# A change to a kernel

A Trainium2 kernel in Tile. Each change is traced through the code before it is run; then its result is given, and at the end why.

## The inputs

From the reference program:

~~~python
D_MODEL = 1024
BATCH = 1
SEQ = 512
DEPTH = 2
GRID_W = 64
CTX_LEN = 256
Q_BLOCK = 128
HEAD_DIM = 64
ROPE_BASE = 10000.0
EPS = 1e-6
D_MIX = D_MODEL
GROUP_WIDTH = D_MIX // 4
D_FF = 4 * D_MODEL
SSD_HEAD_DIM = 64
SSD_HEADS = GROUP_WIDTH // SSD_HEAD_DIM
SSD_INNER = SSD_HEADS * SSD_HEAD_DIM
SSD_GROUPS = 2
SSD_STATE = 64
SSD_CONV = 3
SSD_CHUNK = 128
SSD_CONV_CH = SSD_INNER + 2 * SSD_GROUPS * SSD_STATE
SSD_COLS = SSD_INNER + SSD_CONV_CH + 2 * SSD_HEADS
DIFF_V_DIM = HEAD_DIM
DIFF_HEADS = GROUP_WIDTH // DIFF_V_DIM
DIFF_QK_DIM = DIFF_V_DIM // 2
DIFF_WIDTH = DIFF_HEADS * DIFF_V_DIM
DIFF_COLS = 4 * DIFF_HEADS * DIFF_QK_DIM + DIFF_HEADS * DIFF_V_DIM
GQA_HEADS = GROUP_WIDTH // HEAD_DIM
GQA_KV_HEADS = GQA_HEADS // 2
GQA_COLS = (GQA_HEADS + 2 * GQA_KV_HEADS) * HEAD_DIM
MLA_V_DIM = HEAD_DIM
MLA_HEADS = GROUP_WIDTH // MLA_V_DIM
MLA_NOPE = HEAD_DIM
MLA_ROPE = HEAD_DIM // 2
MLA_Q_LORA = 3 * GROUP_WIDTH // 4
MLA_KV_LORA = GROUP_WIDTH // 2
~~~

The reference program's inputs, by name, type and shape:

~~~text
x: float32 [1, 512, 1024]
c: float32 [1, 1024]
ctx: float32 [1, 256, 1024]
c_ctx: float32 [1024]
mod_w: float32 [2, 1024, 6144]
mod_b: float32 [2, 6144]
norm1_g: float32 [2, 1024]
norm2_g: float32 [2, 1024]
w_in: float32 [2, 1024, 2408]
ssd_conv_w: float32 [2, 512, 3]
ssd_conv_b: float32 [2, 512]
ssd_dt_bias: float32 [2, 2, 4]
ssd_a_log: float32 [2, 2, 4]
ssd_d: float32 [2, 2, 4]
ssd_norm_g: float32 [2, 256]
diff_lambda: float32 [2, 4, 32]
diff_norm_g: float32 [2, 64]
gqa_q_norm: float32 [2, 64]
gqa_k_norm: float32 [2, 64]
mla_q_norm: float32 [2, 192]
mla_kv_norm: float32 [2, 128]
mla_w_uq: float32 [2, 192, 384]
mla_w_ukv: float32 [2, 128, 512]
w_out: float32 [2, 1024, 1024]
mlp_w1: float32 [2, 1024, 4096]
mlp_w2: float32 [2, 4096, 1024]
final_norm_g: float32 [1024]
~~~

## The kernel

This version passes the check below. Parts that the changes do not touch are left out, as marked.

~~~python
import math
from contextlib import ExitStack
import numpy as np
import concourse.bass as bass
import concourse.tile as tile
from concourse import mybir
from concourse.masks import make_identity
from concourse._compat import with_exitstack
F32 = mybir.dt.float32
F32R = mybir.dt.float32r
AF = mybir.ActivationFunctionType
ALU = mybir.AluOpType
AX = mybir.AxisListType
PSUM = bass.MemoryType.PSUM
DRAM = bass.MemoryType.DRAM
P = 128
D = 1024
KT = 8
NX = 512
NC = 256
NT = NX + NC
DEPTH = 2
DFF = 4096
EPS = 1e-6
HALF_SWAP = [(i + 16) % 32 for i in range(32)]
C_Z, C_XS, C_B, C_C, C_DT = 0, 256, 512, 640, 768
C_DQ, C_DK, C_DV = 776, 1032, 1288
C_GQ, C_GK, C_GV = 1544, 1800, 1928
C_CQ, C_CKV, C_KR = 2056, 2248, 2376
def _r(c, n=P):
    return np.arange(c, c + n)
_gq = _r(C_GQ, 256).reshape(4, 2, 32)
_gk = _r(C_GK, P).reshape(2, 2, 32)
TILES = {
# ... lines 35 to 40 left out
T_COLS = np.concatenate([_r(C_DV, 256), _r(C_GV)])
# ... lines 42 to 45 left out
T_SIZE = _o
MSH1, MSC1, MG1, MSH2, MSC2, MG2 = 0, 8, 16, 24, 32, 40
V_MODB, V_N1, V_N2, V_FIN, V_CONVB, V_CONVW, V_SSDG, V_KVG, V_QG, V_DIFFG, V_GQA, V_GK, V_DTB, V_AL, V_DS, V_LAM = (
    0, 48, 56, 64, 72, 76, 88, 90, 91, 93, 94, 96, 97, 105, 113, 117)
V_N = V_LAM + 128
SCRATCH = 1024
# ... lines 52 to 54 left out
    def __init__(self, tc):
        self.tc = tc
        self.live, self.n, self.now = [], 0, 0.0
    def add(self, gen, weight=1.0, ahead=0):
        self.live.append([self.now, self.n, gen, weight, ahead])
        self.n += 1
    def run(self):
        while self.live:
            self.live.sort(key=lambda e: e[:2])
            held = []
            for e in self.live:
                self.now = e[0]
                try:
                    if e[4]:
                        with self.tc.high_priority(e[4]):
                            c = next(e[2])
                    else:
                        c = next(e[2])
                except StopIteration:
                    self.live.remove(e)
                    break
                if c is not None:
                    for x in held:
                        x[0] = max(x[0], e[0])
                    e[0] += c * e[3]
                    break
                held.append(e)
            else:
                raise RuntimeError("weave: no track can go on")
def scaled(gen, w):
    for c in gen:
        yield c if c is None else c * w
def run(gen):
    for c in gen:
        assert c is not None
@with_exitstack
def hybrid_block_kernel(ctx: ExitStack, tc: tile.TileContext, a: dict, out: bass.AP, dbg=None):
    nc = tc.nc
    nc.scalar.preload_act_table_set("natural_log_exp_and_others")
    sb = ctx.enter_context(tc.tile_pool(name="sb", bufs=1))
    pp = ctx.enter_context(tc.tile_pool(name="pp", bufs=1, space=PSUM))
    dp = ctx.enter_context(tc.tile_pool(name="dp", bufs=1, space=DRAM))
    NL, NSM, NP, NWR, NWS, NSD = 43, 4, 6, 7, 4, 3
    TUNE = (
        dict(hop=1.633, hop_d=9.275, w_p=0.938, w_m=4.686, w_o=0.7, w_s=0.95, w_d=1.963, w_g=1.21, w_l=0.702, a_a=-25, a_s=-82, a_p=-72, a_o=-51, a_m=-58),
        dict(hop=2.894, hop_d=6.212, w_p=1.214, w_m=7.847, w_o=1.39, w_s=1.636, w_d=1.655, w_g=1.927, w_l=1.838, a_a=70, a_s=-46, a_p=-79, a_o=-62, a_m=-36),
    )
    K = Ctx()
    K.hop = 1.4
    NT_ = 24
    LAG_D, LAG_P = 2, 2
    NSC = 2
    GAP = 8
    UP_MODS = (1, 2, 3, 4)
    DN_MODS = ((1, 1, 2, 1, 2, 1, 2, 1), (1, 1, 2, 1, 2, 1, 2, 1), (1, 1, 2, 1, 2, 1, 2, 1), (2, 2, 2, 2, 2, 2, 2, 2))
    ORD0 = "gk ga gb cqx z0 xs0 xs1 cq0 b c z1 ckv".split()
    ORD1 = "gk ga gb z0 b xs1 cqx xs0 z1 c cq0 ckv".split()
    AT, AT_M = (2, 8), (0, 4)
    def const(name, shape, dt=F32):
        return sb.tile(shape, dt, name=name, tag=name, bufs=1)
    def unit(name, shape=(P, NT), dt=F32):
        return sb.tile(list(shape), dt, name=name, tag="unit", bufs=NL)
    def pair(name):
        return [unit(f"{name}h", dt=F32R), unit(f"{name}l", dt=F32R)]
    def sm(name, shape=(P, NT), dt=F32):
        return sb.tile(list(shape), dt, name=name, tag="sm", bufs=NSM)
    def sc(name, n):
        return sb.tile([P, n], F32, name=name, tag="sc", bufs=NSC)
    def sd(name, shape):
        return sb.tile(list(shape), F32, name=name, tag="sd", bufs=NSD)
    def pt(name, shape=(P, NT), dt=F32):
        return sb.tile(list(shape), dt, name=name, tag="pt", bufs=NP)
    def tiny(name, n):
        return sb.tile([P, n], F32, name=name, tag="tiny", bufs=NT_)
    def mid(name, n, bufs):
        return sb.tile([P, n], F32, name=name, tag=f"mid{n}", bufs=bufs)
    def ps_s(name):
        return pp.tile([P, 1024], F32, name=name, tag="S", bufs=2)
    def ps_t(name):
        return pp.tile([P, 512], F32, name=name, tag="g", bufs=4)
    def ps_v(name):
        return pp.tile([P, 512], F32, name=name, tag="g", bufs=4)
    def ps_o(name):
        return pp.tile([P, 512], F32, name=name, tag="g", bufs=4)
    def ps_g(name):
        return pp.tile([P, 512], F32, name=name, tag="g", bufs=4)
    def ps_r(name):
        return pp.tile([P, 512], F32, name=name, tag="g", bufs=4)
    act = nc.scalar.activation
    tt = nc.vector.tensor_tensor
    ts = nc.vector.tensor_scalar
    stt = nc.vector.scalar_tensor_tensor
    gtt = nc.gpsimd.tensor_tensor
    gts = nc.gpsimd.tensor_scalar
    mm = nc.tensor.matmul
    ld = nc.sync.dma_start
    def f(ap):
        return ap.bitcast(F32)
    XS = slice(0, NX)
    CS = slice(NX, NT)
    ALL = slice(0, P)
    par = const("par", [P, DEPTH * V_N + 2 * KT])
    ld(par, a["par"])
    h = []
    for k in range(KT):
        hk = unit(f"h0_{k}")
        ld(hk, a["xT"][:, k])
        h.append(hk)
    ident = const("ident", [P, P])
    make_identity(nc, ident)
    ones = const("ones", [P, P])
    nc.gpsimd.memset(ones, 1.0)
    epsT = const("epsT", [P, 1])
    nc.gpsimd.memset(epsT, EPS)
    sel = const("sel", [P, 2])
    tt(out=sel, in0=ident[:, 0:2], in1=ident[:, 32:34], op=ALU.add)
    tt(out=sel, in0=sel, in1=ident[:, 64:66], op=ALU.add)
    tt(out=sel, in0=sel, in1=ident[:, 96:98], op=ALU.add)
    cc = par[:, DEPTH * V_N :]
    cden = mid("cden", 2 * KT, 1)
    ts(cden, cc, -80.0, None, op0=ALU.max)
    act(cden, cden, AF.Exp, scale=-1.0)
    ts(cden, cden, 1.0, None, op0=ALU.add)
    nc.vector.reciprocal(cden, cden)
    sil = sd("sil", (P, KT, 32))
    nc.gpsimd.memset(sil, 0.0)
    tt(out=sil[:, :, 0:2], in0=cc.rearrange("p (k s) -> p k s", s=2), in1=cden.rearrange("p (k s) -> p k s", s=2),
       op=ALU.mult)
    modT = const("modT", [P, DEPTH, 48, 2])
    lay = [Ctx() for _ in range(DEPTH)]
    for l in range(DEPTH):
        lay[l].v = par[:, l * V_N : (l + 1) * V_N]
        lay[l].mod = modT[:, l]
    def col(ap, i):
        return ap[:, i : i + 1]
    mws = {}
    def mod_dma(i):
        for j in range(2):
            for k0 in range(0, KT, 3):
                n = min(3, KT - k0)
                w = (pt if i % 2 else unit)(f"mw{i}_{j}_{k0}", (P, 3, 256))
                ld(w[:, 0:n], a["mod0"][i, j, :, k0 : k0 + n])
                mws[i, j, k0] = w
    def mod_load(i):
        po = ps_o(f"pm{i}")
        for j in range(2):
            for k0 in range(0, KT, 3):
                n = min(3, KT - k0)
                w = mws.pop((i, j, k0))
                for k in range(k0, k0 + n):
                    g = k % 4
                    mm(po[32 * g : 32 * g + 32, 256 * j : 256 * j + 256], sil[:, k], w[:, k - k0], start=k < 4, stop=k >= 4)
        m = sd(f"ms{i}", (P, 512))
        act(m, po, AF.Copy)
        return m
    def mod_done(i, m):
        pq = ps_o(f"pn{i}")
        for j in range(4):
            mm(pq[:, 2 * j : 2 * j + 2], m[:, P * j : P * j + P], sel, start=True, stop=True)
        tt(out=modT[:, 0, 0:16].rearrange("p (a k) s -> p a k s", a=2)[:, :, 2 * i : 2 * i + 2],
           in0=pq[:, 0:8].rearrange("p (a k s) -> p a k s", a=2, s=2),
           in1=lay[0].v[:, V_MODB : V_MODB + 16].rearrange("p (a k) -> p a k", a=2)[:, :, 2 * i : 2 * i + 2].unsqueeze(3)
           .to_broadcast([P, 2, 2, 2]), op=ALU.add)
    cb = const("cb", [P, 2, D])
    def spread_cond():
        for s in range(2):
            for i in range(2):
                po = ps_g(f"pcb{s}{i}")
                for k in range(4):
                    mm(po[:, P * k : P * k + P], sil[:, 4 * i + k, s : s + 1].to_broadcast([P, P]), ident, start=True, stop=True)
                act(cb[:, s, 512 * i : 512 * i + 512], po, AF.Copy)
    junk = const("junk", [P, 512], mybir.dt.bfloat16)
    def mod_block(l, c):
        L = lay[l]
        n = 2 if l + 1 < DEPTH or c < MG1 else 1
        m = tiny(f"ma{l}_{c}", 4)
        for i in range(2):
            w = sb.tile([P, 512], F32, name=f"mv{l}_{c}_{i}", tag="wr", bufs=NWR)
            half = slice(512 * i, 512 * i + 512)
            ld(w, a["modw"][l, c, :, half])
            for s in range(n):
                stt(out=junk, in0=w, scalar=1.0, in1=cb[:, s, half], op0=ALU.mult, op1=ALU.mult,
                    accum_out=m[:, 2 * i + s : 2 * i + s + 1])
        stt(out=L.mod[:, c, 0:n], in0=m[:, 0:n], scalar=col(L.v, V_MODB + c), in1=m[:, 2 : 2 + n], op0=ALU.add, op1=ALU.add)
    LO0 = nc.gpsimd.scalar_tensor_tensor
    LOP = ()
    def mod_gain(l, which, k0, k1):
        L = lay[l]
        off, voff = (MSC1, V_N1) if which == 1 else (MSC2, V_N2)
        key = f"gs{l}_{which}"
        if not hasattr(L, key):
            setattr(L, key, const(key, [P, KT, 2]))
        g = getattr(L, key)
        n = 2 if which == 1 or l + 1 < DEPTH else 1
        stt(out=g[:, k0:k1, 0:n], in0=L.mod[:, off + k0 : off + k1, 0:n], scalar=1.0,
            in1=L.v[:, voff + k0 : voff + k1].unsqueeze(2).to_broadcast([P, k1 - k0, n]), op0=ALU.add, op1=ALU.mult)
        return g
    def rstd(name, srcs, parts, r):
        for i, s in enumerate(parts):
            ps = ps_r(f"{name}_ms{i}")[:, 0 : s.stop - s.start]
            for j, (x, w) in enumerate(srcs):
                mm(ps, w, x[:, s], start=j == 0, stop=j == len(srcs) - 1)
            yield K.hop
            yield from rstd_of(f"{name}_q{i}", ps, r, s)
    def rstd_of(name, ps, r, s):
        q = sm(name)
        act(r[:, s], ps, AF.Ln, bias=epsT)
        act(r[:, s], r[:, s], AF.Exp, scale=-0.5)
        act(q[:, s], r[:, s], AF.Square, scale=math.sqrt(0.5))
        yield K.hop
        stt(out=q[:, s], in0=ps, scalar=EPS, in1=q[:, s], op0=ALU.add, op1=ALU.mult)
        stt(out=r[:, s], in0=q[:, s], scalar=1.5, in1=r[:, s], op0=ALU.subtract, op1=ALU.mult, reverse0=True)
    def split(hi, lo, src, sub=tt):
        act(hi, src, AF.Copy)
        sub(out=lo, in0=src, in1=f(hi), op=ALU.subtract)
    def weights(name, src, m, sub=tt):
        if not isinstance(src, list):
            n = src.shape[1] // 2
            src = [src[:, 0:n], src[:, n : 2 * n]]
        ws = []
        for i, x in enumerate(src):
            w = sb.tile([P, x.shape[1]], F32, name=f"{name}_{i}", tag="wr", bufs=NWR)
            ld(w, x)
            ws.append(w)
        yield
        out = []
        for i, w in enumerate(ws):
            n = w.shape[1]
            s = sb.tile([P, 2, n], F32R, name=f"{name}s{i}", tag="ws", bufs=NWS)
            split(s[:, 0], s[:, 1], w, sub)
            out += [(s[:, 0, k * m : k * m + m], s[:, 1, k * m : k * m + m]) for k in range(n // m)]
            if i == 0:
                yield
        return out
    def gemm(outs, w, xs):
        n = len(w)
        for k in range(n):
            r = w[k][0].shape[0]
            for wi, xi in ((0, 0), (0, 1), (1, 0)):
                for o, t in outs:
                    mm(o, w[k][wi], xs[k][xi][0:r, t], start=k == 0 and wi == 0 and xi == 0, stop=k == n - 1 and wi == 1)
            yield sum(t.stop - t.start for _, t in outs) * 3 / 2400.0
    def big_gemm(name, w, xs, toks, evac, m=P):
        ps = ps_s(name)
        b = toks[0].start
        yield from gemm([(ps[0:m, t.start - b : t.stop - b], t) for t in toks], w, xs)
        evac(ps[0:m, 0 : toks[-1].stop - b], slice(b, toks[-1].stop))
    def side_gemm(name, w, xs, toks, evac, m=P):
        for i, t in enumerate(toks):
            ps = ps_g(f"{name}_{i}")
            yield from gemm([(ps[0:m, 0 : t.stop - t.start], t)], w, xs)
            evac(ps[0:m, 0 : t.stop - t.start], t)
    late = []
    def flush():
        while late:
            run(late.pop(0))
    def flush_to(n):
        while len(late) > n:
            run(late.pop(0))
    def pump(gap):
        beat[0] += 1
        if late and beat[0] % gap == 0:
            try:
                next(late[0])
            except StopIteration:
                late.pop(0)
# ... lines 321 to 324 left out
        def go():
            try:
                next(nxt)
            except StopIteration as e:
                got.append(e.value)
        for i, (_, use) in enumerate(jobs):
# ... lines 331 to 346 left out
    def norm_stats(name, acc, s):
        r = sm(f"{name}_r")
        run(rstd(name, [(acc, ones)], [s], r))
        return r
    def norm_apply(name, rb, h, gain, shift, si, s, xn, ks=range(KT), lo_of=stt):
        n = s.stop - s.start
        for k in ks:
            t = sm(f"{name}_t{k}")
            hi, lo = xn[k][0][:, s], xn[k][1][:, s]
            stt(out=t[:, 0:n], in0=h[k][:, s], scalar=gain[:, k, si : si + 1], in1=rb[:, s], op0=ALU.mult, op1=ALU.mult)
            act(hi, t[:, 0:n], AF.Identity, bias=shift[:, k, si : si + 1])
            lo_of(out=lo, in0=t[:, 0:n], scalar=shift[:, k, si : si + 1], in1=f(hi), op0=ALU.add, op1=ALU.subtract)
    def norm_part(name, h, acc, gain, shift, si, s, xn):
        rb = norm_stats(name, acc, s)
        yield 0
        for k in range(KT):
            norm_apply(name, rb, h, gain, shift, si, s, xn, [k])
            yield 0
    def squares(name, acc, k, h, s, add=gtt):
        if k == 0:
            act(acc[:, s], h[:, s], AF.Square, scale=1.0 / 32)
            return
        q = sm(name)
        act(q[:, s], h[:, s], AF.Square, scale=1.0 / 32)
        (tt if k == KT - 1 else add)(out=acc[:, s], in0=acc[:, s], in1=q[:, s], op=ALU.add)
    def sigmoid_of(t):
        act(t, t, AF.Exp, scale=-1.0)
        act(t, t, AF.Ln, bias=1.0)
        act(t, t, AF.Exp, scale=-1.0)
    def v_weights(l, q):
        return weights(f"wv{l}_{q}", a["wv"][l, :, q], 384, gtt if l == 0 else tt)
    wv = [v_weights(0, q) for q in range(4)]
# ... lines 379 to 386 left out
        tt(out=q[0], in0=q[0], in1=q[1], op=ALU.add)
# ... lines 388 to 391 left out
    def xn_start(i):
# ... lines 393 to 395 left out
        for k in (2 * i, 2 * i + 1):
            t = sm(f"n1_0_t{k}")
            for si, s in ((0, XS), (1, CS)):
                stt(out=t[:, s], in0=h[k][:, s], scalar=g[:, k, si : si + 1], in1=rb[:, s], op0=ALU.mult, op1=ALU.mult)
            for si, s in ((0, XS), (1, CS)):
                act(xn[k][0][:, s], t[:, s], AF.Identity, bias=sh[:, k, si : si + 1])
            late.append((k, t))
        for k, t in late:
            for si, s in ((0, XS), (1, CS)):
                (LO0 if si in LOP else stt)(out=xn[k][1][:, s], in0=t[:, s], scalar=sh[:, k, si : si + 1], in1=f(xn[k][0][:, s]),
                    op0=ALU.add, op1=ALU.subtract)
    def v_start(l):
        lay[l].dv = [unit(f"dv{l}_{i}", (P, 3, 256)) for i in range(2)]
        lay[l].gv = unit(f"gv{l}", (P, 6, P))
        big = [ps_s(f"pv{l}_{i}") for i in range(2)]
        return [big[0][:, 0:384], big[0][:, 512:896], big[1][:, 0:384], big[1][:, 512:896],
                ps_t(f"pva{l}")[:, 0:384], ps_t(f"pvb{l}")[:, 0:384]]
    def v_step(l, vps, w, xn, k):
        for t in range(6):
            for wi, xi in ((0, 0), (1, 0), (0, 1)):
                mm(vps[t], xn[k][xi][:, P * t : P * t + P], w[k % 2][wi],
                   start=k == 0 and wi == 0 and xi == 0, stop=k == KT - 1 and xi == 1)
            yield 0.49
        if k == KT - 1:
            for t in range(6):
                act(lay[l].dv[t // 3][:, t % 3], vps[t][:, 0:256], AF.Copy)
                nc.vector.tensor_copy(lay[l].gv[:, t], vps[t][:, 256:384])
    def value_of(gen):
        while True:
            try:
                next(gen)
            except StopIteration as e:
                return e.value
    with tc.manual_schedule(engines={mybir.EngineType.PE, mybir.EngineType.Activation, mybir.EngineType.DVE}):
        for i, s in enumerate((XS, CS)):
            run(rstd_of(f"n1_0_q{i}", psq[i], rb, s))
        ws = [value_of(wv[0])]
        mod_done(0, mod_load(0))
        xn_start(0)
        ws.append(value_of(wv[1]))
        m = mod_load(1)
        mod_dma(3)
        next(wv[3])
        vps = v_start(0)
        for q in range(4):
            run(v_step(0, vps, ws[q], xn, 2 * q))
            if q < 3:
                mod_done(q + 1, m)
                xn_start(q + 1)
            if q < 2:
                ws.append(value_of(wv[q + 2]))
            run(v_step(0, vps, ws[q], xn, 2 * q + 1))
            if q < 2:
                m = mod_load(q + 2)
    spread_cond()
    tri = const("tri", [P, 2, P])
    neg = const("neg", [P, 2, P])
    for d in range(2):
        s_ = 1 if d == 0 else -1
        nc.gpsimd.affine_select(out=tri[:, d], in_=ones, compare_op=ALU.is_ge, fill=0.0, base=0,
                                pattern=[[s_, P]], channel_multiplier=-s_)
    ts(neg, tri, 1.0, 1e30, op0=ALU.subtract, op1=ALU.mult)
    heads = const("heads", [P, 3, P])
    nc.gpsimd.memset(heads, 0.0)
    for i in range(2):
        nc.gpsimd.memset(heads[64 * i : 64 * i + 64, 0, 64 * i : 64 * i + 64], 1.0)
    for i in range(4):
        nc.gpsimd.memset(heads[32 * i : 32 * i + 32, 1, 32 * i : 32 * i + 32], 1.0)
        for j in range(2):
            c0 = 32 * (i % 2) + 64 * j
            nc.gpsimd.memset(heads[32 * i : 32 * i + 32, 2, c0 : c0 + 32], 1.0)
    B64, B32, B2 = heads[:, 0], heads[:, 1], heads[:, 2]
    rope = const("rope", [P, 2, NX])
    ld(rope, a["rope"][:, 0:2])
    C32, S32 = rope[:, 0], rope[:, 1]
    for l in range(DEPTH):
        L = lay[l]
        L.lam_init = 0.8 - 0.6 * math.exp(-0.3 * l)
        L.dg = const(f"dg{l}", [P, 1])
        ts(L.dg, col(L.v, V_DIFFG), 1.0 - L.lam_init, None, op0=ALU.mult)
        L.gq = const(f"gq{l}", [P, 2])
        ts(L.gq, L.v[:, V_GQA : V_GQA + 2], 0.125, None, op0=ALU.mult)
        L.an = const(f"an{l}", [P, 8])
        act(L.an, L.v[:, V_AL : V_AL + 8], AF.Exp)
        ts(L.an, L.an, -1.0, None, op0=ALU.mult)
        L.ds = const(f"ds{l}", [P, 2])
        tt(out=L.ds, in0=L.v[:, V_DS : V_DS + 2], in1=L.v[:, V_DS + 2 : V_DS + 4], op=ALU.add)
        lp = L.v[:, V_LAM : V_LAM + 128].rearrange("p (u v c) -> p u v c", u=2, v=2)
        lpr = mid(f"lpr{l}", 64, 1).rearrange("p (u c) -> p u c", u=2)
        tt(out=lpr, in0=lp[:, :, 0], in1=lp[:, :, 1], op=ALU.mult)
        ls = tiny(f"ls{l}", 2)
        nc.vector.tensor_reduce(out=ls, in_=lpr, axis=AX.X, op=ALU.add)
        act(ls, ls, AF.Exp)
        L.nlam = const(f"nlam{l}", [P, 1])
        tt(out=L.nlam, in0=ls[:, 1:2], in1=ls[:, 0:1], op=ALU.subtract)
        ts(L.nlam, L.nlam, -L.lam_init, None, op0=ALU.add)
    def rope32(x, rows, name):
        sh = sm(name)
        nc.vector.stream_shuffle(sh[rows, XS], x[rows, XS], HALF_SWAP)
        tt(out=x[rows, XS], in0=x[rows, XS], in1=C32[rows], op=ALU.mult)
        yield K.hop
        gtt(out=sh[rows, XS], in0=sh[rows, XS], in1=S32[rows], op=ALU.mult)
        yield K.hop
        tt(out=x[rows, XS], in0=x[rows, XS], in1=sh[rows, XS], op=ALU.add)
    hd = dp.tile([KT, P, NX], F32, name="hd", tag="hd", bufs=1)
    def mixers(l, xn, yd, h, ys):
        L = lay[l]
        K.__dict__.update(TUNE[l])
        full = l < DEPTH - 1
        TQ = 6 if full else 4
        NQ = NT if full else NX
        BOTH = [XS, CS]
        QT = BOTH if full else [XS]
        raw = {}
        done = set()
        wv = Weave(tc)
        def win(name):
            m = len(TILES[name])
            return weights(f"w{name}{l}", a["win"][l, :, T_OFF[name] : T_OFF[name] + KT * m], m, gtt)
        def keep(name, scale=1.0):
            def evac(ps, s):
                if name not in raw:
                    raw[name] = unit(f"{name}{l}")
                act(raw[name][0 : ps.shape[0], s], ps, AF.Copy, scale=scale)
            return evac
        def proj(name, toks, evac, how, after=None):
            def use(w):
                yield from how(f"p{name}{l}", w, xn, toks, evac, len(TILES[name]))
                if after:
                    wv.add(after(), K.w_p, K.a_p)
            return (lambda: win(name), use)
        def v_jobs():
            vps = []
            def use(w, q):
                if q == 0:
                    flush()
                    vps.extend(v_start(l))
                for k in (2 * q, 2 * q + 1):
                    yield from v_step(l, vps, w, xn, k)
            return [(lambda q=q: v_weights(l, q), lambda w, q=q: use(w, q)) for q in range(4)]
        dst = {}
        def stack(d, hl, r, pat, n):
            for b, s in enumerate(pat):
                ld(f(d[32 * b : 32 * b + 32, 0:n]), f(hl[s][32 * r : 32 * r + 32, 0:n]))
# ... lines 540 to 554 left out
        def scores(name, passes, t):
            u = Unit()
            u.name, u.t = name, t
            u.k0, u.n = (0, NT) if t < 4 else (NX, NC)
            u.ps = ps_s(f"{name}_s")
            cuts = [(0, 512), (512, 768)] if u.n == NT else [(0, 256)]
            for i, (q, k) in enumerate(passes):
                for b, e_ in cuts:
                    mm(u.ps[:, b:e_], q[:, P * t : P * t + P], k[:, u.k0 + b : u.k0 + e_], start=i == 0, stop=i == len(passes) - 1)
            return u
        def maxed(u):
            u.m = tiny(f"{u.name}_m", 3)
            nc.vector.tensor_reduce(out=u.m[:, 0:1], in_=u.ps[:, 0 : u.n], axis=AX.X, op=ALU.max, negate=True)
        def exped(u):
            u.p = pt(f"{u.name}_p")[:, 0 : u.n]
            act(u.p, u.ps[:, 0 : u.n], AF.Exp, bias=u.m[:, 0:1], accum_out=u.m[:, 1:2])
        def inverse(u):
            u.r = u.m[:, 2:3]
            nc.vector.reciprocal(u.r, u.m[:, 1:2])
        def transposed(u):
            u.pt = pt(f"{u.name}_pt")
            for b in range(0, u.n, 384):
                n = min(384, u.n - b)
                ps = ps_t(f"{u.name}_t{b}")
                for i in range(0, n, P):
                    nc.tensor.transpose(ps[:, i : i + P], u.p[:, b + i : b + i + P], ident)
                act(u.pt[:, b : b + n], ps[:, 0:n], AF.Copy)
        def pv(us, vcols):
            u = us[0]
            o = ps_v(f"{u.name}_o")
            n = u.n // P
            for i in range(n):
                for hh in range(2):
                    mm(o[64 * hh : 64 * hh + 64, 0:P], vcols(hh, u.k0 // P + i), us[hh].pt[:, P * i : P * i + P],
                       start=i == 0, stop=i == n - 1)
            return o[:, 0:P]
        def attend(begin, rest, middle, vcols, store, s_cost, lag=1):
# ... lines 592 to 594 left out
            for i in range(n + lag + 1):
# ... lines 596 to 604 left out
                d = i - lag - 1
                if d >= 0 and d % 2 == 1:
                    store(us[d].t, pv(us[d - 1 : d + 1], vcols))
                    yield us[d].n * 0.0032
        def finish(i, yo):
            ld(yd[i, :, 0:NQ], yo[:, 0:NQ])
            yield K.hop_d
            done.add(f"y{i}")
        def diff_attn(j):
            while ("d", j) not in done:
                yield None
            yo = unit(f"yo{l}_{j}")
            def begin(t, hh):
                a, b = [scores(f"d{l}_{j}_{t}_{hh}_{m}", [(dst["dq", j, hh, m], dst["dk", j, hh, m])], t) for m in range(2)]
                a.b = b
                maxed(a)
                return a
            def rest(a):
                b, n = a.b, a.n
                exped(a)
                maxed(b)
                exped(b)
                inverse(a)
                gtt(out=a.p, in0=a.p, in1=a.r.to_broadcast([P, n]), op=ALU.mult)
            def middle(a):
                b = a.b
                inverse(b)
                ts(b.r, b.r, L.nlam, None, op0=ALU.mult)
                stt(out=a.p, in0=b.p, scalar=b.r, in1=a.p, op0=ALU.mult, op1=ALU.add)
            def vcols(hh, kt):
                return L.dv[kt // 3][:, kt % 3, 64 * (2 * j + hh) : 64 * (2 * j + hh) + 64]
            def store(t, o):
                nc.vector.tensor_copy(yo[:, P * t : P * t + P], o)
            yield from attend(begin, rest, middle, vcols, store, 0.00084, LAG_D)
            def post():
                q, r = sm(f"dsq{l}_{j}"), sm(f"dr{l}_{j}")
                act(q[:, 0:NQ], yo[:, 0:NQ], AF.Square, scale=0.125)
                yield K.hop
                yield from rstd(f"dn{l}_{j}", [(q, B64)], QT, r)
                stt(out=yo[:, 0:NQ], in0=yo[:, 0:NQ], scalar=L.dg, in1=r[:, 0:NQ], op0=ALU.mult, op1=ALU.mult)
                yield from finish(2 + j, yo)
            wv.add(post(), K.w_p, K.a_p)
        def plain_attn(name, j, jobs, vcols, kout, flag, s_cost):
            while flag not in done:
                yield None
            yo = unit(f"y{name}{l}_{j}")
            def begin(t, hh):
                u = scores(f"{name}{l}_{j}_{t}_{hh}", jobs()[2 * j + hh], t)
                maxed(u)
                return u
            def middle(u):
                inverse(u)
                ts(u.p, u.p, u.r, None, op0=ALU.mult)
            def store(t, o):
                act(yo[:, P * t : P * t + P], o, AF.Copy)
            yield from attend(begin, exped, middle, lambda hh, kt: vcols(2 * j + hh, kt), store, s_cost, LAG_P)
            if kout == 4:
                wv.add(finish(kout + j, yo), K.w_p)
            else:
                split_y(kout + j, yo)
        def gnorm(name, xs_, w, count, gains, parts):
            n = parts[-1].stop
            sqs, r = [], sm(f"{name}_r")
            for i, (m, x) in enumerate(xs_):
                q = sm(f"{name}_s{i}")
                act(q[0:m, 0:n], x[0:m, 0:n], AF.Square, scale=count ** -0.5)
                sqs.append((q[0:m], w[0:m]))
            yield K.hop
            yield from rstd(name, sqs, parts, r)
            for (m, x), g in zip(xs_, gains):
                stt(out=x[0:m, 0:n], in0=x[0:m, 0:n], scalar=g[0:m], in1=r[0:m, 0:n], op0=ALU.mult, op1=ALU.mult)
        gks, gqs = [], []
        def gqa_k():
            x = raw["gk"]
            L.r64 = [unit(f"r64{l}_{i}", (P, NX)) for i in range(2)]
            for i in range(2):
                ld(L.r64[i], a["rope"][:, 2 + i])
            C64, S64 = L.r64
            yield from gnorm(f"gkn{l}", [(P, x)], B2, 64, [col(L.v, V_GK)], BOTH)
# ... lines 684 to 734 left out
        def mla_prep():
# ... lines 736 to 753 left out
            for k, m in ((0, P), (1, 64)):
                wu = sb.tile([P, 384], F32, name=f"wu{l}_{k}", tag="wr", bufs=NWR)
                ld(wu[0:m], a["wuq"][l, P * k : P * k + m])
                wus.append(sb.tile([P, 2, 384], F32R, name=f"wus{l}_{k}", tag="ws", bufs=NWS))
                split(wus[k][0:m, 0], wus[k][0:m, 1], wu[0:m])
            wk = sb.tile([P, 512], F32, name=f"wk{l}", tag="wr", bufs=NWR)
            ld(wk, a["wukv"][l])
            wks = sb.tile([P, 2, 512], F32R, name=f"wks{l}", tag="ws", bufs=NWS)
# ... lines 762 to 770 left out
            def wsl(o, n):
                return [tuple(wus[k][0:m, i, o : o + n] for i in range(2)) for k, m in ((0, P), (1, 64))]
            msc = 96.0 ** -0.5
            qr = sm(f"qr{l}")
            def ev(ps, s):
                act(qr[:, s], ps, AF.Copy, scale=msc)
# ... lines 777 to 786 left out
                def evq(ps, s):
                    for hh in range(2):
                        src = ps[64 * hh : 64 * hh + 64]
                        hi, lo = qs[hh][0][0:64, s], qs[hh][1][0:64, s]
                        act(hi, src, AF.Copy, scale=msc)
                        stt(out=lo, in0=src, scalar=msc, in1=f(hi), op0=ALU.mult, op1=ALU.subtract)
                def evk(ps, s):
                    for hh in range(2):
                        split(ks[hh][0][0:64, s], ks[hh][1][0:64, s], ps[64 * hh : 64 * hh + 64])
# ... lines 796 to 807 left out
        S = Ctx()
# ... lines 809 to 878 left out
        def silu_z(name):
            def evac(ps, s):
                if name not in raw:
                    raw[name] = unit(f"sz{name}{l}")
                t = sc(f"zt{name}{l}_{s.start}", s.stop - s.start)
                ts(t, ps, -80.0, None, op0=ALU.max)
                sigmoid_of(t)
                tt(out=raw[name][:, s], in0=ps, in1=t, op=ALU.mult)
            return evac
# ... lines 888 to 940 left out
        def ssd_chunk(t):
# ... lines 942 to 947 left out
            for d in range(2):
# ... lines 949 to 956 left out
                for hh in range(4):
                    stt(out=ee[:, hh], in0=pe[:, P * hh : P * hh + P], scalar=S.nb[:, d, t, hh : hh + 1], in1=neg[:, d],
                        op0=ALU.add, op1=ALU.add)
                act(ee, ee, AF.Exp)
                e_.append(ee)
                yield K.hop
            gtt(out=e_[0], in0=e_[0], in1=e_[1], op=ALU.add)
            yield K.hop
            for g in range(2):
                r = slice(64 * g, 64 * g + 64)
                pg = ps_o(f"pg{l}_{t}_{g}")
                mm(pg[:, 0:P], bm[r, tk], cmx[r, tk], start=True, stop=True)
                tt(out=e_[0][:, 2 * g : 2 * g + 2], in0=e_[0][:, 2 * g : 2 * g + 2],
                   in1=pg[:, 0:P].unsqueeze(1).to_broadcast([P, 2, P]), op=ALU.mult)
                gtt(out=ea[:, 2 * g : 2 * g + 2], in0=ea[:, 2 * g : 2 * g + 2],
                    in1=S.cd[g][:, tk].unsqueeze(1).to_broadcast([P, 2, P]), op=ALU.mult)
            yield K.hop
            py = ps_o(f"py{l}_{t}")
            for j in range(2):
                o = py[:, P * j : P * j + P]
                for hh in range(2):
                    hd_ = 2 * j + hh
                    mm(o[64 * hh : 64 * hh + 64], xtm[:, 64 * hd_ : 64 * hd_ + 64], e_[0][:, hd_], start=True, stop=False)
                for hh in range(2):
                    hd_ = 2 * j + hh
                    mm(o[64 * hh : 64 * hh + 64], hs[:, 64 * hd_ : 64 * hd_ + 64], ea[:, hd_], start=False, stop=True)
                stt(out=xs_[j][:, tk], in0=xs_[j][:, tk], scalar=L.ds[:, j : j + 1], in1=o, op0=ALU.mult, op1=ALU.add)
            yield 1.3
        def ready(j):
            if ("dk", j, 1, 1) in dst and ("dq", j, 1, 1) in dst:
                done.add(("d", j))
        def dproj(n, how):
            toks = BOTH if n[:2] == "dk" else QT
            def after():
                yield from diff_prep(n[:2], int(n[2]))
                yield K.hop_d
                ready(int(n[2]))
            return proj(n, toks, keep(n, 1.0 if n[:2] == "dk" else 32.0 ** -0.5), how, after)
        def setter(flag, fn=None, hop=None):
            def after():
                if fn:
                    yield from fn()
                yield hop or K.hop
                done.add(flag)
            return after
        def gproj(n, how=side_gemm):
            toks = BOTH if n in ("cqx", "b", "xs0", "xs1", "gk", "ckv") else QT
            ev = {"b": lambda: conv("b", 2), "c": lambda: conv("c", 3), "xs0": lambda: conv("xs0", 0),
                  "xs1": lambda: conv("xs1", 1), "z0": lambda: silu_z("z0"), "z1": lambda: silu_z("z1")}.get(
                      n, lambda: keep(n))()
            after = {"cqx": setter("dt", ssd_dt), "gk": setter("gk", gqa_k), "gb": setter("g", gqa_q, K.hop_d),
                     "c": setter("ssd"), "z1": setter("z"), "ckv": setter("mla")}.get(n)
            return proj(n, toks, ev, how, after)
        def modjobs():
            if l == 0:
                for c in range(MG1, MG2):
                    yield c
        def support():
            if full:
                jobs = [dproj("dk0", big_gemm), dproj("dq0", side_gemm), dproj("dk1", side_gemm), dproj("dq1", side_gemm)]
            else:
                jobs = [dproj("dq0", side_gemm)] + v_jobs() + [dproj("dk0", side_gemm), dproj("dq1", side_gemm), dproj("dk1", side_gemm)]
            jobs += [gproj(n) for n in (ORD0 if full else ORD1)]
            yield from ahead(jobs, AT)
            while "mla" not in done:
                yield None
            yield from mla_prep()
            done.add("support")
        def attn():
            for j in range(2):
                yield from scaled(diff_attn(j), K.w_d)
            for j in range(2):
                yield from scaled(plain_attn(
                    "g", j, lambda: [[(gqs[i], gks[i // 2][0]), (gqs[i], gks[i // 2][1])] for i in range(4)],
                    lambda hh, kt: L.gv[:, kt, 64 * (hh // 2) : 64 * (hh // 2) + 64], 4, "g", 0.00084), K.w_g)
            for j in range(2):
                yield from scaled(plain_attn(
                    "m", j, lambda: mjobs,
                    lambda hh, kt: L.mv[kt // 3][:, kt % 3, 64 * hh : 64 * hh + 64], 6, ("m", j), 0.00126), K.w_l)
        def mods():
            for c in modjobs():
                mod_block(l, c)
                yield K.w_m
            done.add("mods")
        def split_y(i, y):
            ys[i] = pair(f"ys{l}_{i}")
            split(ys[i][0][:, 0:NQ], ys[i][1][:, 0:NQ], y[:, 0:NQ])
        def out1():
            while not done >= {f"y{i}" for i in range(6)} | {"support", "mods"}:
                yield None
            for k in range(KT):
                hk = unit(f"h{l + 1}_{k}")
                ld(hk[:, 0:NQ], a["xT"][:, k, 0:NQ] if l == 0 else hd[k])
                h.append(hk)
            for k in range(6):
                y32 = sm(f"y32{l}_{k}")
                ld(y32[:, 0:NQ], yd[k, :, 0:NQ])
                split_y(k, y32)
                yield K.hop
            si, s = parts(full)[0]
            yield from ahead([(lambda k=k: weights(f"wo{l}_{k}", a["wout"][l, k, :, 0 : 6 * P], P),
                               lambda w, k=k: side_gemm(f"po{l}_{k}", w, ys, [s], residual(L, h, k, si, MG1)))
                              for k in range(KT)], AT)
        for gen, w, p in ((attn(), 1.0, K.a_a), (support(), 1.0, 0), (ssd_track(), K.w_s, K.a_s), (mods(), 1.0, K.a_m), (out1(), K.w_o, K.a_o)):
            wv.add(gen, w, p)
        wv.run()
    def residual(L, h, k, si, mg):
        def evac(ps, s):
            stt(out=h[k][:, s], in0=ps, scalar=L.mod[:, mg + k, si : si + 1], in1=h[k][:, s], op0=ALU.mult, op1=ALU.add)
        return evac
    def parts(full):
        return [(0, XS), (1, CS)] if full else [(0, slice(0, 256)), (0, slice(256, 512))]
    for l in range(DEPTH):
        L = lay[l]
        full = l < DEPTH - 1
        NQ = NT if full else NX
        toks = [XS, CS] if full else [XS]
        flush_to(1 if l else 0)
        if l:
            for k in range(KT):
                ld(hd[k], h[k][:, XS])
        if dbg:
            dbg(f"xn{l}", [f(x) for x2 in xn for x in x2])
        yd = dp.tile([KT, P, NT], F32, name=f"yd{l}", tag=f"yd{l}", bufs=1)
        h, ys = [], {}
# ... lines 1082 to 1085 left out
        def out_done(k, si, s):
            squares(f"sq1_{l}_{k}_{s.start}", acc, k, h[k], s)
            if k == KT - 1:
                late.append(norm_part(f"n2_{l}_{s.start}", h, acc, gain2, L.mod[:, MSH2 : MSH2 + 8], si, s, xn2))
        def out2_jobs(si, s):
            def use(w, k4):
                for k in range(k4, k4 + 4):
                    c = k - k4
                    yield from big_gemm(f"pq{l}_{k}", [w[c], w[4 + c]], [ys[6], ys[7]], [s], residual(L, h, k, si, MG1))
                    out_done(k, si, s)
            return [(lambda k4=k4: weights(f"wq{l}_{k4}", [a["wout2"][l, i, :, P * k4 : P * k4 + 512] for i in range(2)], P, gtt),
                     lambda w, k4=k4: use(w, k4)) for k4 in (0, 4)]
        def out_jobs(si, s):
            def use(w, k):
                yield from big_gemm(f"pr{l}_{k}", w, ys, [s], residual(L, h, k, si, MG1))
                out_done(k, si, s)
            return [(lambda k=k: weights(f"wr{l}_{k}", a["wout"][l, k], P), lambda w, k=k: use(w, k)) for k in range(KT)]
        mod_now = iter(range(MG2, 48) if l == 0 else ())
        mod_next = iter(range(48) if l + 1 < DEPTH else ())
        def next_mod(g):
            if g == 0:
                c = next(mod_now, None)
                if c is not None:
                    mod_block(l, c)
            else:
                c = next(mod_next, None)
                if c is not None:
                    mod_block(l + 1, c)
        at = {}
        def up_jobs(g, ss):
            def use(w, i):
                if g == 0 and i == 0:
                    flush_to(ss[0].start == 0)
                def evac(ps, s):
                    if (g, i) not in at:
                        at[g, i] = pair(f"a{l}_{g}_{i}")
                    n = s.stop - s.start
                    r = sm(f"r{l}_{g}_{i}_{s.start}")[:, 0:n]
                    hi, lo = at[g, i][0][:, s], at[g, i][1][:, s]
                    act(r, ps, AF.Relu)
                    act(hi, r, AF.Square)
                    gtt(out=r, in0=r, in1=r, op=ALU.mult)
                    tt(out=lo, in0=r, in1=f(hi), op=ALU.subtract)
                yield from big_gemm(f"p1{l}_{g}_{i}_{ss[0].start}", w, xn2, ss, evac)
                if g == 0 or i in UP_MODS:
                    next_mod(g)
            return [(lambda i=i: weights(f"w1{l}_{g}_{i}_{ss[0].start}", a["w1"][l, 8 * g + i], P, gtt if g == 0 and l == 0 and i % 2 else tt), lambda w, i=i: use(w, i))
                    for i in range(8)]
        def down_jobs(g, si, ss, last=None):
            def use(w, k):
                def evac(ps, s):
                    for i, t in enumerate(ss):
                        residual(L, h, k, si + i, MG2)(ps[:, t.start - s.start : t.stop - s.start], t)
                yield from big_gemm(f"p2{l}_{g}_{k}_{ss[0].start}", w, [at[g, i] for i in range(8)], ss, evac)
                for _ in range(DN_MODS[g][k] if len(ss) > 1 or g < 3 else 2):
                    next_mod(g + 1)
                if last:
                    last(k)
            return [(lambda k=k: weights(f"w2{l}_{g}_{k}_{ss[0].start}", a["w2"][l, g, k], P, gtt if g == 3 else tt), lambda w, k=k: use(w, k))
                    for k in range(KT)]
        nxt = {}
        def last_step(si, s):
            def step(k):
                if not nxt:
                    nxt["acc"] = sm(f"acc2_{l}")
                    if l + 1 < DEPTH:
# ... lines 1152 to 1156 left out
                if l + 1 < DEPTH:
                    late.append(norm_part(f"n1_{l + 1}_{s.start}", h, nxt["acc"], nxt["gain"], lay[l + 1].mod[:, MSH1 : MSH1 + 8],
                                          si, s, nxt["xn"]))
                else:
# ... lines 1161 to 1178 left out
def _axial(rot_dim):
    f4 = np.float32
    rows = NX // 64
    row = np.repeat(np.arange(rows), 64).astype(f4)
    colm = np.tile(np.arange(64), rows).astype(f4)
    n = rot_dim // 4
    inv = (f4(10000.0) ** (-np.arange(n, dtype=f4) / f4(n))).astype(f4)
    ang = np.concatenate([row[:, None] * inv, colm[:, None] * inv], axis=-1).astype(f4)
    return np.cos(ang).astype(f4), np.sin(ang).astype(f4)
def _rope_tables():
    out = np.zeros((P, 4, NX), np.float32)
    c, s = _axial(32)
    sgn = np.where(np.arange(P) % 32 < 16, -1.0, 1.0).astype(np.float32)
    out[:, 0] = c.T[np.arange(P) % 16]
    out[:, 1] = s.T[np.arange(P) % 16] * sgn[:, None]
    c, s = _axial(64)
    out[:, 2] = c.T[np.arange(P) % 32]
    out[:, 3] = s.T[np.arange(P) % 32]
    return out
def _layout(i):
    i = {n: np.asarray(v) for n, v in i.items()}
    def cols(v):
        return v.reshape(-1, P).T
    def rep(v):
        return np.broadcast_to(v.reshape(1, -1), (P, v.size))
    def ktiles(w):
        return w.reshape(-1, P, w.shape[1]).transpose(1, 0, 2)
    def blocks(w):
        return ktiles(w).reshape(P, KT, -1, P).transpose(2, 0, 1, 3).reshape(-1, P, KT * P)
    par = []
    for l in range(DEPTH):
        qg = np.concatenate([i["mla_q_norm"][l], i["mla_q_norm"][l][0:64]])
        ds = i["ssd_d"][l]
        par += [cols(i["mod_b"][l]), cols(i["norm1_g"][l]), cols(i["norm2_g"][l]), cols(i["final_norm_g"]),
                cols(i["ssd_conv_b"][l]), i["ssd_conv_w"][l].reshape(4, P, 3).transpose(1, 0, 2).reshape(P, 12),
                cols(i["ssd_norm_g"][l]), cols(i["mla_kv_norm"][l]), cols(qg), cols(np.tile(i["diff_norm_g"][l], 2)),
                cols(np.concatenate([np.tile(i["gqa_q_norm"][l][0:32], 4), np.tile(i["gqa_q_norm"][l][32:64], 4)])),
                cols(np.concatenate([np.tile(i["gqa_k_norm"][l][0:32], 2), np.tile(i["gqa_k_norm"][l][32:64], 2)])),
                rep(i["ssd_dt_bias"][l]), rep(i["ssd_a_log"][l]),
                np.stack([np.repeat(ds[d, 2 * j : 2 * j + 2], 64) for d in range(2) for j in range(2)], axis=1),
                rep(i["diff_lambda"][l])]
    par.append(np.stack([cols(i["c"][0]), cols(i["c_ctx"])], axis=2).reshape(P, 2 * KT))
    win, wv, modw, wout, w1, w2, wuq, wukv = [], [], [], [], [], [], [], []
    uq = np.concatenate([np.arange(64) + 96 * h for h in range(4)] + [np.arange(64, 96) + 96 * h for h in range(4)])
    ukv = np.concatenate([np.arange(64) + 128 * h for h in range(4)] + [np.arange(64, 128) + 128 * h for h in range(4)])
    for l in range(DEPTH):
        w = i["w_in"][l]
        win.append(np.concatenate([ktiles(w[:, c]).reshape(P, -1) for c in TILES.values()], axis=1))
        wv.append(ktiles(w[:, T_COLS]).reshape(P, 4, 2 * 384))
        modw.append(i["mod_w"][l].T.reshape(-1, P, D))
        wout.append(blocks(i["w_out"][l]))
        w1.append(blocks(i["mlp_w1"][l]))
        w2.append(np.stack([blocks(i["mlp_w2"][l][1024 * g : 1024 * g + 1024]) for g in range(4)]))
        wuq.append(i["mla_w_uq"][l][:, uq])
        wukv.append(i["mla_w_ukv"][l][:, ukv])
    d = {"par": np.concatenate(par, axis=1), "xT": ktiles(np.concatenate([i["x"][0], i["ctx"][0]], axis=0).T),
         "rope": _rope_tables(), "win": np.stack(win), "wv": np.stack(wv), "modw": np.stack(modw), "mod0": i["mod_w"][0][:, 0 : 2 * D].reshape(KT, P, 2, 4, 256).transpose(3, 2, 1, 0, 4),
         "wout": np.stack(wout), "wout2": i["w_out"][:, 768:].reshape(DEPTH, 2, P, D), "w1": np.stack(w1), "w2": np.stack(w2), "wuq": np.stack(wuq), "wukv": np.stack(wukv)}
    return {n: np.ascontiguousarray(v) for n, v in d.items()}
def kernel(**inputs):
    import concourse.bacc as _bacc
    from concourse.bass_utils import run_bass_kernel_spmd as _run
    nc = _bacc.Bacc("TRN2", target_bir_lowering=False, num_devices=1, dynamic_dma_scratch_size=SCRATCH)
    arrays, args = {}, {}
    for name, v in _layout(inputs).items():
        arrays[f"in_{name}_dram"] = v
        args[name] = nc.dram_tensor(f"in_{name}_dram", v.shape, mybir.dt.from_np(v.dtype), kind="ExternalInput").ap()
    out = nc.dram_tensor("out_0_dram", (KT, P, NX), F32, kind="ExternalOutput").ap()
    with tile.TileContext(nc, schedule_with_timeline_sim=True) as tc:
        hybrid_block_kernel(tc, args, out)
    r = _run(nc, [arrays], core_ids=[0])
    return np.ascontiguousarray(r.results[0]["out_0_dram"].reshape(D, NX).T).reshape(1, NX, D)
~~~

## The check

Each version is built for the chip and then run in the instruction-level simulator with its race detector on. The run must end, and the outputs must be finite and agree with the reference within bounds. A version can fail by a data race, a semaphore race, a deadlock, NaN or inf, wrong values, a read of memory that it has not written, or a refusal by the build. The simulator fills memory that was never written with NaN and refuses most reads of bytes that still belong to an earlier tile. Tile gives a tile its slot at its first write; tiles of one tag take their slots in the order in which the code first writes them, while other ready work may be reordered; a deadlock over slots is found when the kernel is built. The race detector takes semaphore waits and drains, with what follows from them, as order. Queue order serves between TensorE's matmuls and transposes, except in the row-tile case below; on another engine it does not order a compute instruction's write after an earlier compute instruction's read, whatever the distance. It also counts as data races, when nothing orders them, two engines on one PSUM bank and 32-partition quadrant, reads included; two matmuls from different row tiles of one tiling mode into one bank and quadrant; and two Pool instructions in which different Q7 cores both read or both write the same 16 partitions, the cores being counted from each operand's start partition. A wait on an engine's compute instruction covers its earlier compute instructions. Most reads of SBUF or PSUM bytes last written under another tensor's name are refused, padding included.

## Change 1, to the kernel above

~~~diff
--- before.py
+++ after.py
@@ -146,7 +146,10 @@
     stt = nc.vector.scalar_tensor_tensor
     gtt = nc.gpsimd.tensor_tensor
     gts = nc.gpsimd.tensor_scalar
-    mm = nc.tensor.matmul
+    def mm(*args, **kw):
+        r = nc.tensor.matmul(*args, **kw)
+        K.last = r.ins
+        return r
     ld = nc.sync.dma_start
     def f(ap):
         return ap.bitcast(F32)
@@ -176,7 +179,7 @@
     act(cden, cden, AF.Exp, scale=-1.0)
     ts(cden, cden, 1.0, None, op0=ALU.add)
     nc.vector.reciprocal(cden, cden)
-    sil = sd("sil", (P, KT, 32))
+    sil = const("sil", [P, KT, 32])
     nc.gpsimd.memset(sil, 0.0)
     tt(out=sil[:, :, 0:2], in0=cc.rearrange("p (k s) -> p k s", s=2), in1=cden.rearrange("p (k s) -> p k s", s=2),
        op=ALU.mult)
@@ -215,27 +218,64 @@
            in0=pq[:, 0:8].rearrange("p (a k s) -> p a k s", a=2, s=2),
            in1=lay[0].v[:, V_MODB : V_MODB + 16].rearrange("p (a k) -> p a k", a=2)[:, :, 2 * i : 2 * i + 2].unsqueeze(3)
            .to_broadcast([P, 2, 2, 2]), op=ALU.add)
-    cb = const("cb", [P, 2, D])
+    cb = {}
     def spread_cond():
         for s in range(2):
             for i in range(2):
                 po = ps_g(f"pcb{s}{i}")
                 for k in range(4):
                     mm(po[:, P * k : P * k + P], sil[:, 4 * i + k, s : s + 1].to_broadcast([P, P]), ident, start=True, stop=True)
-                act(cb[:, s, 512 * i : 512 * i + 512], po, AF.Copy)
-    junk = const("junk", [P, 512], mybir.dt.bfloat16)
+                cb[s, i] = mk(f"cb{s}{i}")
+                act(cb[s, i], po, AF.Copy)
+    def mk(name):
+        return sb.tile([P, 512], F32, name=name, tag="mk", bufs=4)
     def mod_block(l, c):
         L = lay[l]
         n = 2 if l + 1 < DEPTH or c < MG1 else 1
         m = tiny(f"ma{l}_{c}", 4)
+        junk = sb.tile([P, 512], mybir.dt.bfloat16, name=f"junk{l}_{c}", tag="sc", bufs=NSC)
         for i in range(2):
             w = sb.tile([P, 512], F32, name=f"mv{l}_{c}_{i}", tag="wr", bufs=NWR)
             half = slice(512 * i, 512 * i + 512)
             ld(w, a["modw"][l, c, :, half])
             for s in range(n):
-                stt(out=junk, in0=w, scalar=1.0, in1=cb[:, s, half], op0=ALU.mult, op1=ALU.mult,
+                stt(out=junk, in0=w, scalar=1.0, in1=cb[s, i], op0=ALU.mult, op1=ALU.mult,
                     accum_out=m[:, 2 * i + s : 2 * i + s + 1])
         stt(out=L.mod[:, c, 0:n], in0=m[:, 0:n], scalar=col(L.v, V_MODB + c), in1=m[:, 2 : 2 + n], op0=ALU.add, op1=ALU.add)
+    def mod_quads():
+        L = lay[0]
+        n = (48 - MG1) // 4
+        ws = {}
+        def load(i):
+            if i < 4 * n:
+                for k in (2 * (i % 4), 2 * (i % 4) + 1):
+                    ws[i, k] = mk(f"mk{i}_{k}")
+                    ld(ws[i, k], a["modk"][i // 4, :, k])
+        def spread(q, m):
+            c0 = MG1 + 4 * q
+            pq = ps_g(f"pl{q}")
+            nc.tensor.transpose(pq[:, 0:P], m, ident)
+            tt(out=L.mod[:, c0 : c0 + 4], in0=pq[:, 0:P].rearrange("p (g s) -> p g s", g=4)[:, :, 0:2],
+               in1=L.v[:, V_MODB + c0 : V_MODB + c0 + 4].unsqueeze(2).to_broadcast([P, 4, 2]), op=ALU.add)
+        load(0)
+        m = None
+        for i in range(4 * n):
+            load(i + 1)
+            yield 1.6 if i % 4 == 0 else 0.8
+            with tc.issue_after(K.last):
+                if m is not None:
+                    spread(i // 4 - 1, m)
+                    m = None
+                if i % 4 == 0:
+                    po = ps_g(f"pk{i}")
+                for k in (2 * (i % 4), 2 * (i % 4) + 1):
+                    w = ws.pop((i, k))
+                    for g in range(4):
+                        mm(po[32 * g : 32 * g + 32, 0:P], sil[:, k], w[:, P * g : P * g + P], start=k == 0, stop=k == KT - 1)
+            if i % 4 == 3:
+                m = sc(f"mq{i}", P)
+                act(m, po[:, 0:P], AF.Copy)
+        spread(n - 1, m)
     LO0 = nc.gpsimd.scalar_tensor_tensor
     LOP = ()
     def mod_gain(l, which, k0, k1):
@@ -447,7 +487,6 @@
             run(v_step(0, vps, ws[q], xn, 2 * q + 1))
             if q < 2:
                 m = mod_load(q + 2)
-    spread_cond()
     tri = const("tri", [P, 2, P])
     neg = const("neg", [P, 2, P])
     for d in range(2):
@@ -625,7 +664,7 @@
                 maxed(b)
                 exped(b)
                 inverse(a)
-                gtt(out=a.p, in0=a.p, in1=a.r.to_broadcast([P, n]), op=ALU.mult)
+                ts(a.p, a.p, a.r, None, op0=ALU.mult)
             def middle(a):
                 b = a.b
                 inverse(b)
@@ -1007,10 +1046,6 @@
             after = {"cqx": setter("dt", ssd_dt), "gk": setter("gk", gqa_k), "gb": setter("g", gqa_q, K.hop_d),
                      "c": setter("ssd"), "z1": setter("z"), "ckv": setter("mla")}.get(n)
             return proj(n, toks, ev, how, after)
-        def modjobs():
-            if l == 0:
-                for c in range(MG1, MG2):
-                    yield c
         def support():
             if full:
                 jobs = [dproj("dk0", big_gemm), dproj("dq0", side_gemm), dproj("dk1", side_gemm), dproj("dq1", side_gemm)]
@@ -1034,9 +1069,10 @@
                     "m", j, lambda: mjobs,
                     lambda hh, kt: L.mv[kt // 3][:, kt % 3, 64 * hh : 64 * hh + 64], 6, ("m", j), 0.00126), K.w_l)
         def mods():
-            for c in modjobs():
-                mod_block(l, c)
-                yield K.w_m
+            if l == 0:
+                for _ in range(MG2 - MG1):
+                    yield next(quads) * K.w_m
+                next(quads)
             done.add("mods")
         def split_y(i, y):
             ys[i] = pair(f"ys{l}_{i}")
@@ -1066,6 +1102,7 @@
         return evac
     def parts(full):
         return [(0, XS), (1, CS)] if full else [(0, slice(0, 256)), (0, slice(256, 512))]
+    quads = mod_quads()
     for l in range(DEPTH):
         L = lay[l]
         full = l < DEPTH - 1
@@ -1100,13 +1137,12 @@
                 yield from big_gemm(f"pr{l}_{k}", w, ys, [s], residual(L, h, k, si, MG1))
                 out_done(k, si, s)
             return [(lambda k=k: weights(f"wr{l}_{k}", a["wout"][l, k], P), lambda w, k=k: use(w, k)) for k in range(KT)]
-        mod_now = iter(range(MG2, 48) if l == 0 else ())
+        mod_now = quads if l == 0 else iter(())
         mod_next = iter(range(48) if l + 1 < DEPTH else ())
         def next_mod(g):
             if g == 0:
-                c = next(mod_now, None)
-                if c is not None:
-                    mod_block(l, c)
+                if l == 0 and next(mod_now, None) is None and not cb:
+                    spread_cond()
             else:
                 c = next(mod_next, None)
                 if c is not None:
@@ -1232,7 +1268,7 @@
         wuq.append(i["mla_w_uq"][l][:, uq])
         wukv.append(i["mla_w_ukv"][l][:, ukv])
     d = {"par": np.concatenate(par, axis=1), "xT": ktiles(np.concatenate([i["x"][0], i["ctx"][0]], axis=0).T),
-         "rope": _rope_tables(), "win": np.stack(win), "wv": np.stack(wv), "modw": np.stack(modw), "mod0": i["mod_w"][0][:, 0 : 2 * D].reshape(KT, P, 2, 4, 256).transpose(3, 2, 1, 0, 4),
+         "rope": _rope_tables(), "win": np.stack(win), "wv": np.stack(wv), "modw": np.stack(modw), "modk": i["mod_w"][0][:, P * MG1 :].reshape(KT, P, -1, 512).transpose(2, 1, 0, 3), "mod0": i["mod_w"][0][:, 0 : 2 * D].reshape(KT, P, 2, 4, 256).transpose(3, 2, 1, 0, 4),
          "wout": np.stack(wout), "wout2": i["w_out"][:, 768:].reshape(DEPTH, 2, P, D), "w1": np.stack(w1), "w2": np.stack(w2), "wuq": np.stack(wuq), "wukv": np.stack(wukv)}
     return {n: np.ascontiguousarray(v) for n, v in d.items()}
 def kernel(**inputs):
~~~

### Trace

1. Hunks in order.
   - `mm` becomes a wrapper that stores `r.ins` in `K.last`.
   - `sil` moves from tag "sd" to a constant of 1024 bytes a partition.
   - `cb` becomes a dict of four [P, 512] tiles under the new tag "mk" (bufs=4). `junk` becomes a bf16 tile under tag "sc".
   - `mod_quads` is new. It loads `modk`, makes matmuls into PSUM tag "g", copies to an "sc" tile, then transposes and writes `L.mod`.
   - The early `spread_cond()` and `modjobs` go.
   - One GpSimd multiply in diff attention becomes `ts` on VectorE.
   - `mods` and `next_mod(0)` now draw from one generator, `quads`. `_layout` adds `modk`.

2. Wrapper. `K = Ctx()` precedes the `def mm`, and `K.__dict__.update(TUNE[l])` has no key `last`. Every caller passes the same arguments. The first `issue_after(K.last)` comes in `mixers`, after the matmuls of the manual schedule, so `K.last` exists. The edge goes to TensorE instructions only, from an older matmul to newer ones, so the traced edges point forward.

3. `sil`. It was an "sd" tile and must now live until the last quad and `spread_cond`. Does anything overwrite it? `const` gives it its own tag with bufs=1, and both `memset` and `tt` write it before any matmul.

4. SBUF. The old `cb` was 2·1024·4 = 8192 bytes and the new "mk" tag is 4·2048 = 8192. `junk` gave back 1024 bytes and `sil` took 1024. An "sc" slot already holds up to 512 fp32 through `silu_z`, so bf16 [P, 512] fits. Growth is zero.

5. "mk" slots.
   - `load(0)` takes slots 0 and 1, and `load(1)` takes 2 and 3.
   - The body for i=0 reads the first two, then `load(2)` reuses them. A middle trip, i=15, has 15 and 16 alive, which makes four.
   - At i=31, `load(32)` does nothing because 32 < 32 is false.
   - The four `cb` tiles are traced after all of these, once the generator is exhausted. Each new tile waits only for earlier readers.

6. Matmuls. `sil[:, k]` is [128, 32] and `w[:, P*g : P*g+P]` is [128, 128]. The output is 32 partitions at 32·g, 128 columns. These are four column tiles with full rows, so no row tiles share a bank. `start=k == 0` occurs once per quadrant. By the PSUM page of the Trainium skill the zero region is bank × quadrant, so starting quadrant g leaves the other three alone. All 128 partitions are written before `act(m, po[:, 0:P])`.

7. Transpose and indices. m row 32g+s, column p is the modulation of channel block g, condition s. After the transpose, column 32g+s holds partition p. `rearrange("p (g s) -> p g s", g=4)[:, :, 0:2]` picks s=0,1, which matches `L.mod[:, c0:c0+4]` of shape [P, 4, 2].
   For `modk`, columns 2048..6143 are reshaped to (8, 128, 8, 512) and transposed by (2, 1, 0, 3), giving [quad, p, k, 512]. `a["modk"][i // 4, :, k]` is [P, 512] and fits the tile.

8. Diff attention. `ts(a.p, a.p, a.r, None, op0=ALU.mult)` has a [P, 1] scalar and SBUF operands and is legal on VectorE. `inverse(a)` writes `a.r` just before it, and Tile puts the wait.

9. How far does the generator get before the second norm? Here n = (48−16)/4 = 8, so there are 32 trips. The first `next` stops at the yield of i=0, with no body run. The k-th `next` stops at the yield of i=k−1, after bodies 0..k−2.
   - `mods` loops MG2−MG1 = 40−16 = 24 times and stops at the yield of i=23.
   - The extra `next(quads)` runs body 23, sets `m = sc("mq23", P)`, enters i=24, runs `load(25)` and stops at `yield 1.6`.

10. What is in `L.mod` then? `spread` for a quad sits behind the yield of the following trip: `if m is not None: spread(i // 4 - 1, m)`. Body 4 writes quad 0 (16..19), and body 20 writes quad 4 (32..35). Quad 5 has c0 = 16+20 = 36 and is written only in body 24, on the 26th `next`. So at `done.add("mods")` columns 36..39 of layer 0 are unwritten. `mod_done` wrote only 0..15.

11. Does anything read 36..39 before the 26th `next`? MSC2 = 32, and `mod_gain` for which=2 reads `L.mod[:, off + k0 : off + k1, 0:n]`, which over k = 4..7 is 36..39. The call that makes `gain2` is in lines left out. Its latest possible place still follows from printed lines: `out_done` passes `gain2` to `norm_part`. The first up job then does `flush_to(ss[0].start == 0)`, which leaves at most one entry of `late`. Thus the XS part runs `norm_apply` for all eight k with `gain[:, k, si : si + 1]`.

12. Could `next_mod(0)` come earlier? It is called in `up_jobs`, after `flush_to` and after `big_gemm`; `down_jobs` calls `next_mod(g + 1)`, never 0. `mod_now` has no other printed user. The out jobs that come before do not touch it. So the 26th `next` is traced after the XS norm has consumed gain columns 4..7. The old code finished `mod_block(0, c)` for all c up to 39 inside `mixers`, and that writer is gone.

13. Could the scheduler rescue it? Tile follows trace order for dependencies. The write of 36..39 comes after the read in the trace and would be held behind it, so on every schedule the gain reads bytes of `modT` that nothing wrote. They hold the NaN fill, and `modT` is a constant with its own tag, so no older tile supplies them.

14. Remaining places. Up jobs of g=0 give eight calls, nexts 26..33. The 33rd ends the generator after `spread(7)`, returns None and calls `spread_cond`. `not cb` stops a second call. The `mod_block(1, c)` calls from `next_mod(1)` on find `cb` filled. Quad 7 (44..47) is traced before the down jobs read MG2, so the count works out there. Only quad 5 is late.

15. Weighing. Slots, banks, shapes and engines close. The finding of steps 9 to 13 is certain in every schedule: layer 0's second norm gain reads modulation columns 36..39 before any write. The forecast is a read of never-written memory. A NaN report would be the same fault seen one step later.

Verdict before the run: it reads memory that it has not written, or goes out of bounds (chance of passing: 6 in 100).

### Result

The version read memory that it had not written, or went out of bounds.

~~~text
RuntimeError: Attempt to read data for sbuf tensor modT_103 (id: 21) accessed memory that's partially uninitialized
~~~

## Trying a fix

Steps 9 to 13 found this fault: `modT_103` in the message is the constant behind `L.mod`, partially uninitialized because columns 36..39 await the 26th `next`. A repair must trace quad 5's `spread` before `mods` reports done. Doing it at trip 23 leaves the count of yields unchanged.

~~~diff
--- before.py
+++ after.py
@@ -276,4 +276,8 @@
                 m = sc(f"mq{i}", P)
                 act(m, po[:, 0:P], AF.Copy)
+                if MG1 + i + 1 == MG2:
+                    with tc.issue_after(K.last):
+                        spread(i // 4, m)
+                    m = None
         spread(n - 1, m)
     LO0 = nc.gpsimd.scalar_tensor_tensor
~~~

At i = 23, 16 + 23 + 1 equals 40, so the 25th `next` now writes columns 36..39 before `done.add("mods")`, and `m = None` prevents a second spread. The eight up jobs still make calls 26 to 33, and no `pk` tile stays open between the phases. The transpose now waits directly on its copy, which depends only on earlier work. Slot totals are unchanged; the remaining risk is a fault later in the run that this one hid. Chance of passing: 85 in 100.

The patched version passed the check.

The run confirms that quad 5's columns were the missing ones and that the version passes with them written inside `mods`; the patched version was not run on a chip. The patch is a cure: the data exists before its reader. It gives up quad 5's one-trip gap between copy and transpose; the other quads keep theirs, save the last, which had none. The try asked for more than is needed: the write must be traced before the gain call, which stands in left-out lines. The pass shows that writing inside `mods` is early enough, not that it is the only place.

## Why change 1 failed

The deciding rule is the check's own: bytes that nothing has written may not be read. The trace order that breaks it comes from the code. Before the change each `mod_block(0, c)` wrote its own column when called and kept nothing pending, so finishing the loop in `mods` meant that columns 16 to 39 were in place. On a chip (not run) the gain would take whatever those bytes held, so layer 0's second norm would be wrong for k = 4 to 7.

The trace in hindsight. The forecast was right, and steps 9 to 12 decided it. Step 14, and the try that repeats its count, rest on a left-out caller: eight calls is the count of one pass over `up_jobs` at g=0, and `flush_to(ss[0].start == 0)` provides for another pass. The eight of the first pass already reach the 33rd draw, and `not cb` keeps later calls harmless, so a second pass would not change the verdict. The place of the gain call was also left out, but step 11 bounded it by printed lines. The first run settles that columns were missing; the pass of the patched version bears out the banks beyond that point.

To carry over. When a generator defers a write past a yield and its consumer draws a fixed number of times, count which draw performs the last write the next phase reads. Recount the draws whenever a yield is added or moved.
